# A change to a kernel

A Trainium2 kernel in Tile. Each change is traced through the code before it is run; then its result is given, and at the end why.

## The inputs

From the reference program:

~~~python
D_MODEL = 1024
BATCH = 1
SEQ = 512
DEPTH = 1
HEAD_DIM = 64
BLOCK = 128
N_META = 16
META_PAD = BLOCK - N_META
WINDOW = 128
ROPE_THETA = 10000.0
RMS_EPS = 1e-6
NEG_INF = -1e30
SWA_Q_HEADS = 16
SWA_KV_HEADS = 4
SWA_GROUP = SWA_Q_HEADS // SWA_KV_HEADS
SWA_WIDTH = SWA_Q_HEADS * HEAD_DIM
DIFF_HEADS = 8
DIFF_V_DIM = 2 * HEAD_DIM
DIFF_WIDTH = DIFF_HEADS * DIFF_V_DIM
D_FF = ((8 * D_MODEL // 3 + 255) // 256) * 256
QA_COLS = SWA_Q_HEADS * HEAD_DIM
KA_COLS = SWA_KV_HEADS * HEAD_DIM
VA_COLS = SWA_KV_HEADS * HEAD_DIM
QB_COLS = DIFF_HEADS * 2 * HEAD_DIM
KB_COLS = DIFF_HEADS * 2 * HEAD_DIM
VB_COLS = DIFF_WIDTH
GATE_COLS = 2 * D_MODEL
IN_COLS = QA_COLS + KA_COLS + VA_COLS + QB_COLS + KB_COLS + VB_COLS + GATE_COLS
kernel_name = "hybrid_swa_sink_diffattn_gated_encoder"
_drawn_inputs = setup_inputs
def setup_inputs(seed: int = 0) -> dict:
    key = jax.random.key(seed)
    ks = jax.random.split(key, 20)
    f32 = jnp.float32
    def nrm(k, shape, scale):
        return jax.random.normal(k, shape, f32) * scale
    def gain(k, shape):
        return 1.0 + 0.02 * jax.random.normal(k, shape, f32)
    return {
        "x": nrm(ks[0], (BATCH, SEQ, D_MODEL), 1.0),
        "meta_tokens": nrm(ks[1], (N_META, D_MODEL), 1.0),
        "pre_mix_gain": gain(ks[2], (DEPTH, D_MODEL)),
        "w_in": nrm(ks[3], (DEPTH, D_MODEL, IN_COLS), D_MODEL ** -0.5),
        "b_gate": nrm(ks[4], (DEPTH, GATE_COLS), 0.1),
        "attn_sink": nrm(ks[5], (DEPTH, SWA_Q_HEADS), 0.5),
        "lambda_q1": nrm(ks[6], (DEPTH, HEAD_DIM), 0.1),
        "lambda_k1": nrm(ks[7], (DEPTH, HEAD_DIM), 0.1),
        "lambda_q2": nrm(ks[8], (DEPTH, HEAD_DIM), 0.1),
        "lambda_k2": nrm(ks[9], (DEPTH, HEAD_DIM), 0.1),
        "diff_subln_gain": gain(ks[10], (DEPTH, DIFF_V_DIM)),
        "w_branch_swa": nrm(ks[11], (DEPTH, SWA_WIDTH, D_MODEL), SWA_WIDTH ** -0.5),
        "w_branch_diff": nrm(ks[12], (DEPTH, DIFF_WIDTH, D_MODEL), DIFF_WIDTH ** -0.5),
        "w_out": nrm(ks[13], (DEPTH, D_MODEL, D_MODEL), D_MODEL ** -0.5),
        "post_mix_gain": gain(ks[14], (DEPTH, D_MODEL)),
        "pre_ffn_gain": gain(ks[15], (DEPTH, D_MODEL)),
        "w_ffn_in": nrm(ks[16], (DEPTH, D_MODEL, 2 * D_FF), D_MODEL ** -0.5),
        "w_ffn_out": nrm(ks[17], (DEPTH, D_FF, D_MODEL), D_FF ** -0.5),
        "post_ffn_gain": gain(ks[18], (DEPTH, D_MODEL)),
    }
def setup_inputs(seed=0):
    import zlib
    import numpy as np
    out = dict(_drawn_inputs(seed))
    spreads = {}
    factors = {'attn_sink': 62.024,
     'lambda_k2': 8.0,
     'diff_subln_gain': 2.922,
     'post_mix_gain': 3.476,
     'pre_ffn_gain': 3.403,
     'post_ffn_gain': 17.949,
     'lambda_q1': 3.443}
    for name, (base, spread) in spreads.items():
        noise = np.random.default_rng([zlib.crc32(name.encode()), seed]).standard_normal(out[name].shape)
        drawn = base * np.exp(spread * noise) if base else spread * noise
        out[name] = __import__('jax').numpy.asarray(drawn.astype(out[name].dtype))
    for name, factor in factors.items():
        out[name] = (out[name] * factor).astype(out[name].dtype)
    return out
~~~

## The kernel

This version passes the check below. Parts that the changes do not touch are left out, as marked.

~~~python
from contextlib import ExitStack
import numpy as np
import concourse.bass as bass
import concourse.tile as tile
from concourse import mybir
F32 = mybir.dt.float32
F32R = mybir.dt.float32r
BF16 = mybir.dt.bfloat16
AF = mybir.ActivationFunctionType
ALU = mybir.AluOpType
AX = mybir.AxisListType
PSUM = bass.MemoryType.PSUM
P = 128
D = 1024
KT = D // P
NTOK = 512
NMETA = 16
EXT = NTOK + NMETA
HALF = EXT // 2
KX = EXT + NMETA
DFF = 2816
NFF = DFF // P
LAMBDA_INIT = 0.8 - 0.6 * 1.0
EPS = 1e-6
class Order:
# ... lines 26 to 36 left out
    def run(self, gens):
        st = [{"g": g, "r": 0.0, "c": None, "d": False} for g in gens]
        while True:
            moved = False
            if self.pend and self.pend[0][0] <= self.t:
                _, cost, fn = self.pend.pop(0)
# ... lines 43 to 46 left out
            for s in st:
# ... lines 48 to 54 left out
                if s["r"] > self.t:
                    nxt.append(s["r"])
# ... lines 57 to 75 left out
        self.tag, self.mk, self.tile, self.slot = tag, mk, None, None
# ... lines 77 to 85 left out
        self.deps, self.alloc, self.bufs, self.done, self.start = set(), [], [], None, None
class Plan:
    SLACK = {-1: 0.0, 0: 0.0, 1: 0.4, 2: 1.5, 3: 2.0, 4: 3.0, 5: 6.0, 6: 8.0, 7: 15.0}
    AFTER = dict(PE=0.22, ACT=0.07, DVE=0.07, POOL=0.12, SP=0.1)
    def __init__(self, tags):
        self.slots = {t: [0.0] * n for t, n in tags.items()}
        self.tasks, self.sigs, self.bufs, self.last = [], {}, [], {}
    def buf(self, tag=None, mk=None):
        b = Buf(tag, mk)
        self.bufs.append(b)
# ... lines 96 to 99 left out
        b.slot = self.slots[tag].index(0.0)
        self.slots[tag][b.slot] = None
        return b
    def ready(self, b, t):
        k = Task(-1, "SP", 0.0, None, 0, False, 0.0)
        k.start = k.done = t
        b.writers.append(k)
    def task(self, eng, cost, fn, r=(), w=(), dep=(), keep=(), on=(), sig=None, prio=9, port=False, land=0.0,
# ... lines 108 to 118 left out
        for b in set(list(r) + list(w) + list(keep)):
            if not b.users and b.tag is not None and b.slot is None:
                k.alloc.append(b)
            b.users.append(k)
            b.left += 1
            k.bufs.append(b)
        for b in w:
            b.writers.append(k)
        if chain is not None:
            if chain in self.last:
                k.deps.add(self.last[chain])
            self.last[chain] = k
        k.deps.discard(k)
        self.tasks.append(k)
        return k
    def run(self):
# ... lines 135 to 138 left out
        while any(todo.values()):
            best = None
            for e, ks in todo.items():
                cand = []
                for k in ks:
# ... lines 144 to 163 left out
                    cand.append((max(t, free[e], port if k.port else 0.0), due, k))
# ... lines 165 to 167 left out
                t, _, k = min((c for c in cand if c[0] <= t0 + 0.12), key=lambda c: (c[1], c[2].n))
# ... lines 169 to 175 left out
            if k.eng == "PE" and t > free["PE"]:
                self.idle.append((free["PE"], t - free["PE"], k))
# ... lines 178 to 186 left out
            k.fn()
            for b in k.bufs:
                b.left -= 1
                if not b.left and b.tag is not None:
                    self.slots[b.tag][b.slot] = max(u.done + (0.0 if u.eng == "PE" else 0.0) for u in b.users)
        self.end = max(k.done for k in self.tasks)
def encoder(ctx, tc, I, out, dbg=None):
    nc = tc.nc
    act, dve, pool, pe, sp = nc.scalar, nc.vector, nc.gpsimd, nc.tensor, nc.sync
    dbg = dbg or {}
    def dump(name, ap):
        if name in dbg:
            sp.dma_start(out=dbg[name], in_=ap)
    const = ctx.enter_context(tc.tile_pool(name="const", bufs=1))
    wp = ctx.enter_context(tc.tile_pool(name="wp", bufs=3))
    big = ctx.enter_context(tc.tile_pool(name="big", bufs=1))
    def sub_hi(lo, src, hi, eng=None):
        (eng or dve).tensor_tensor(out=lo, in0=src, in1=hi.bitcast(F32), op=ALU.subtract)
    def split(hi, lo, src, scale=None, eng=None):
        if scale is None:
            act.copy(out=hi, in_=src)
            sub_hi(lo, src, hi, eng)
        else:
            act.activation(out=hi, in_=src, func=AF.Copy, scale=scale)
            dve.scalar_tensor_tensor(out=lo, in0=src, scalar=scale, in1=hi.bitcast(F32),
                                     op0=ALU.mult, op1=ALU.subtract)
    nw = [0]
    def load_w(src, k=KT, dst=None):
        raw = wp.tile([P, k, D // k], F32, tag="wr", name="wr", bufs=RB)
        sp.dma_start(out=raw, in_=src.rearrange("p (k c) -> p k c", k=k))
        if dst is None:
            dst = [wp.tile([P, k, D // k], F32R, tag=t, name=t) for t in ("wh", "wl")]
# ... lines 219 to 237 stand in the diff
                k == 0, k == KT - 1)
            yield 3 * mm_t(c1 - c0), 0.0
    def proj(*a):
        for _ in proj_g(*a):
            pass
    def rsqrt_cols(pl, ss, n, scale, tag, extra=None, bufs=1):
        m = ss.shape[1]
        v, h, y, z = (pl.tile([P, m], F32, tag=tag + c, name=tag + c, bufs=bufs) for c in "vhyz")
        if extra is None:
            dve.tensor_scalar(out=v[:n], in0=ss, scalar1=scale, scalar2=EPS, op0=ALU.mult, op1=ALU.add)
        else:
            dve.scalar_tensor_tensor(out=v[:n], in0=ss, scalar=scale, in1=extra, op0=ALU.mult, op1=ALU.add)
        pool.tensor_tensor(out=y[:n], in0=v[:n], in1=mhalf[:n, 0:m], op=ALU.pow)
        dve.tensor_scalar(out=h[:n], in0=v[:n], scalar1=-0.5, scalar2=1.0, op0=ALU.mult, op1=ALU.mult)
        if m == 1:
            dve.scalar_tensor_tensor(out=z[:n], in0=y[:n], scalar=h[:n], in1=y[:n], op0=ALU.mult, op1=ALU.mult)
        else:
            dve.tensor_tensor(out=z[:n], in0=y[:n], in1=y[:n], op=ALU.mult)
            dve.tensor_tensor(out=z[:n], in0=z[:n], in1=h[:n], op=ALU.mult)
        dve.scalar_tensor_tensor(out=y[:n], in0=z[:n], scalar=1.5, in1=y[:n], op0=ALU.add, op1=ALU.mult)
# ... lines 258 to 265 stand in the diff
    g08 = const.tile([P, 1], F32, name="g08")
    nlam = const.tile([P, 1], F32, name="nlam")
    qsc = const.tile([P, 1], F32, name="qsc")
    mhalf = const.tile([P, 8], F32, name="mhalf")
    epsc = const.tile([P, 1], F32, name="epsc")
    mgain = vec[:, 0:8]
    low, sign = vec[:, 41:42], vec[:, 42:43]
    zero = const.tile([P, 256], F32, name="zero")
    NB = 8
    LAT = dict(norm=8.32)
    RB = 3
    RT = 5
    manual = tc.manual_schedule(engines={mybir.EngineType.PE})
    manual.__enter__()
    od = Order()
# ... lines 281 to 286 stand in the diff
    sd = []
    def s_one():
        return sap.tile([P, 512], F32, tag="Sw", name="Sw")
    def s_two(name):
        if not sd:
            swap.__exit__(None, None, None)
            sd.append(ctx.enter_context(tc.tile_pool(name="sd", bufs=1, space=PSUM)))
        return sd[0].tile([P, 2, 512], F32, tag="S", name=name)
    def pr_t(n=512):
        t = ps.tile([P, 512], F32, tag="pr", name="pr", bufs=3)
        return t[:, 0:n]
    def tr_t():
        return ps.tile([P, 512], F32, tag="tr", name="tr", bufs=2)
    start = tc.manual_schedule(engines={mybir.EngineType.DVE, mybir.EngineType.Activation, mybir.EngineType.SP})
    start.__enter__()
    warm = atp.tile([P, P], BF16, tag="rt", name="warm", bufs=RT)
    dve.memset(warm, 0.0)
    wps = ps.tile([P, 512], F32, tag="av", name="wps")
    for _ in range(60):
        pe.matmul(out=wps[:, 0:P], lhsT=warm, rhs=warm, start=True, stop=True)
    xh = big.tile([P, KT, EXT], F32R, tag="xh", name="xh")
    xl = big.tile([P, KT, EXT], F32R, tag="xl", name="xl")
    X = (xh, xl)
    xn = big.tile([P, 4, D], F32, tag="t1", name="xn")
    xm = big.tile([NMETA, D], F32, tag="oh", name="xm")
    sp.dma_start(out=vec, in_=I["vec"])
    xr = [zp.tile([P, 2, EXT], F32, tag="kk", name="xr", bufs=4) for _ in range(4)]
    def x_load(k):
        sp.dma_start(out=xr[k // 2][:, k % 2], in_=I["xT"][k])
    def x_split(k):
        r = xr[k // 2][:, k % 2]
        act.activation(out=xh[:, k, :], in_=r, func=AF.Copy, scale=mgain[:, k:k + 1])
        dve.scalar_tensor_tensor(out=xl[:, k, :], in0=r, scalar=mgain[:, k:k + 1],
                                 in1=xh[:, k, :].bitcast(F32), op0=ALU.mult, op1=ALU.subtract)
    def w_half(w, n, h):
        if h == 0:
            w.extend([wp.tile([P, KT, P], F32, tag="wr", name="wr", bufs=RB),
                      wp.tile([P, KT, P], F32R, tag="wh", name="wh"), wp.tile([P, KT, P], F32R, tag="wl", name="wl")])
        ks = slice(h * KT // 2, (h + 1) * KT // 2)
        sp.dma_start(out=w[0][:, ks], in_=I["w_in"][n].rearrange("p (k c) -> p k c", k=KT)[:, ks])
        split(w[1][:, ks], w[2][:, ks], w[0][:, ks])
# ... lines 328 to 339 left out
    wV = load_w(I["w_in"][2], dst=[atp.tile([P, KT, P], F32R, tag="p", name="wV", bufs=2) for _ in range(2)])
    wV2 = load_w(I["w_in"][3])
    for t in range(4):
        sp.dma_start(out=xn[:, t], in_=I["x"][t * P:(t + 1) * P])
    sp.dma_start(out=xm, in_=I["meta"])
    sp.dma_start(out=ident, in_=I["ident"])
    sp.dma_start(out=rot, in_=I["rot"])
# ... lines 347 to 351 left out
    onesf = atp.tile([P, P], F32, tag="rt", name="onesf", bufs=RT)
# ... lines 353 to 357 left out
    for k in range(KT):
        for hs, w in ((kA, wA), (kB, wB)):
            for s in range(2):
                cs = slice(s * HALF, (s + 1) * HALF)
                mm3(hs[s], (w[0][:, k, :], w[1][:, k, :]), (xh[:, k, cs], xl[:, k, cs]),
# ... lines 363 to 366 left out
    ss = const.tile([P, 5], F32, name="ss")
    pool.memset(ss, 1.0)
    for t in range(5):
        src, n = (xn[:, t], P) if t < 4 else (xm, NMETA)
        jk = atp.tile([P, D], BF16, tag="rt", name="jk", bufs=RT)
        if t % 2 == 0:
            act.activation(out=jk[:n], in_=src, func=AF.Square, accum_out=ss[:n, t:t + 1])
        else:
            dve.tensor_tensor_reduce(out=jk[:n], in0=src, in1=src, scale=1.0, scalar=0.0,
                                     op0=ALU.mult, op1=ALU.add, accum_out=ss[:n, t:t + 1])
    kraw = [atp.tile([P, EXT], F32, tag="q", name="kraw", bufs=8) for _ in range(2)]
    for s in range(2):
        cs = slice(s * HALF, (s + 1) * HALF)
        act.copy(out=kraw[0][:, cs], in_=kA[s])
        act.copy(out=kraw[1][:, cs], in_=kB[s])
    rst = rsqrt_cols(const, ss, P, 1.0 / D, "r0")
    rps = ps.tile([P, 512], F32, tag="av", name="rps")
    for t in range(4):
        rb = atp.tile([P, P], F32, tag="rt", name="rb", bufs=RT)
        dve.tensor_copy(out=rb, in_=rst[:, t:t + 1].broadcast_to([P, P]))
        pe.transpose(out=rps[:, t * P:(t + 1) * P], in_=rb, identity=ident)
    rb = atp.tile([P, P], F32, tag="rt", name="rb", bufs=RT)
    dve.tensor_copy(out=rb, in_=rst[:, 4:5].broadcast_to([P, P]))
    pe.transpose(out=Sw[1][:, 0:P], in_=rb, identity=ident)
    act.copy(out=rbc[:, NMETA:EXT], in_=rps)
    act.copy(out=rbc[:, 0:NMETA], in_=Sw[1][:, 0:NMETA])
    pool.tensor_scalar(out=hb, in0=vec[:, 8:24], scalar1=0.5, scalar2=1.0, op0=ALU.mult, op1=ALU.mult)
    pool.tensor_scalar(out=nsink, in0=vec[:, 24:40], scalar1=-1.0, scalar2=1.0, op0=ALU.mult, op1=ALU.mult)
    pool.tensor_scalar(out=g08, in0=vec[:, 40:41], scalar1=1.0 - LAMBDA_INIT, scalar2=1.0, op0=ALU.mult, op1=ALU.mult)
    lt = atp.tile([P, 4, 64], F32, tag="rt", name="lt", bufs=RT)
    sp.dma_start(out=lt, in_=I["lam"])
    lj = atp.tile([P, 2, 64], F32, tag="rt", name="lj", bufs=RT)
    ls = const.tile([P, 2], F32, name="ls")
    for c in range(2):
        dve.tensor_tensor_reduce(out=lj[:, c], in0=lt[:, 2 * c], in1=lt[:, 2 * c + 1], scale=1.0,
                                 scalar=0.0, op0=ALU.mult, op1=ALU.add, accum_out=ls[:, c:c + 1])
    act.activation(out=ls, in_=ls, func=AF.Exp)
    dve.tensor_tensor(out=nlam, in0=ls[:, 1:2], in1=ls[:, 0:1], op=ALU.subtract)
    dve.tensor_scalar(out=nlam, in0=nlam, scalar1=-LAMBDA_INIT, scalar2=None, op0=ALU.add)
    bd1 = atp.tile([P, 512], F32R, tag="rt", name="bdm", bufs=RT)
    for c in range(2):
        pool.tensor_copy(out=bd1[:, c * 256:(c + 1) * 256], in_=zero)
    mk1 = atp.tile([P, 416], F32, tag="rt", name="mk1", bufs=RT)
    mk2 = atp.tile([P, 400], F32, tag="rt", name="mk2", bufs=RT)
    sp.dma_start(out=mk1, in_=I["mask1"])
    sp.dma_start(out=mk2, in_=I["mask2"])
    start.__exit__(None, None, None)
    pl = Plan(dict(pr=3, tr=2, S=1, Sh=2, av=1, wr=RB, wh=3, wl=3, hl=1, kk=4, q=8, p=2, v=2, vm=2, ah=2, al=2,
                   ta=2, tb=1, vt=1, rt=RT, ma=3))
    T, buf = pl.task, pl.buf
    def sb(tag, shape, dt, name, n, pool_=None):
        return buf(tag, lambda: (pool_ or atp).tile(shape, dt, tag=tag, name=name, bufs=n))
    def bank(tag, n, name):
        return buf(tag, lambda: ps.tile([P, 512], F32, tag=tag, name=name, bufs=n))
    nfill = [0]
    def weights(src, dep=()):
        nfill[0] += 1
        pr_ = 50 + nfill[0]
        wr = sb("wr", [P, KT, P], F32, "wr", RB, wp)
        wh, wl = (sb(t, [P, KT, P], F32R, t, 3, wp) for t in ("wh", "wl"))
        T("SP", 0.35, lambda: sp.dma_start(out=wr.t, in_=src.rearrange("p (k c) -> p k c", k=KT)),
          w=[wr], dep=dep, prio=pr_, land=3.6 if nfill[0] > 3 else 0.3)
        T("ACT", 1.05, lambda: act.copy(out=wh.t, in_=wr.t), r=[wr], w=[wh], prio=pr_)
        if nfill[0] % 2:
            T("POOL", 2.65, lambda: sub_hi(wl.t, wr.t, wh.t, pool), r=[wr, wh], w=[wl], prio=pr_, port=True)
        else:
            T("DVE", 1.23, lambda: sub_hi(wl.t, wr.t, wh.t), r=[wr, wh], w=[wl], prio=pr_, port=True)
        return wh, wl
    def products(w, x, xb, c0, c1, dep=()):
        wh, wl = w
        pb = bank("pr", 3, "pr")
        for k in range(KT):
            T("PE", 3 * mm_t(c1 - c0),
              lambda k=k: mm3(pb.t[:, 0:c1 - c0], (wh.t[:, k, :], wl.t[:, k, :]),
                              (x[0][:, k, c0:c1], x[1][:, k, c0:c1]), k == 0, k == KT - 1),
              r=[wh, wl] + xb, w=[pb], dep=dep, prio=20 + nfill[0])
        return pb
    def rope_t(hl, pa, pb, c0, n, p0, o0, scale, more=False):
# ... lines 445 to 447 left out
        def half(t, src, i):
            dve.tensor_tensor(out=t.t[:, :, 0:n], in0=src.t[:, p0:p0 + n].unsqueeze(1).broadcast_to([P, 2, n]),
                              in1=rot[:, i:i + 2, c0:c0 + n], op=ALU.mult)
        def low(o, n):
            dve.scalar_tensor_tensor(out=hl.t[:, :, 1, o:o + n], in0=ta.t[:, :, 0:n], scalar=scale,
                                     in1=hl.t[:, :, 0, o:o + n].bitcast(F32), op0=ALU.mult, op1=ALU.subtract)
        def high(o, n):
            act.activation(out=hl.t[:, :, 0, o:o + n], in_=ta.t[:, :, 0:n], func=AF.Copy, scale=scale)
        T("DVE", 0.15 + 0.55 * m, lambda: half(ta, pa, 1), r=[pa, ROT], w=[ta], prio=3)
        T("DVE", 0.15 + 0.55 * m, lambda: half(tb, pb, 0), r=[pb, ROT], w=[tb], prio=3)
        T("POOL", 0.05 + 1.3 * m, lambda: pool.tensor_tensor(out=ta.t[:, :, 0:n], in0=ta.t[:, :, 0:n],
                                                             in1=tb.t[:, :, 0:n], op=ALU.add),
          r=[tb], w=[ta], prio=3, port=True)
        parts = [(o0, n, m)] + [(EXT, NMETA, 0.06)] * more
        for o, w, f in parts:
            T("ACT", 0.18 + 0.55 * f, lambda o=o, w=w: high(o, w), r=[ta], w=[hl], prio=3)
        for o, w, f in parts:
            T("DVE", 0.19 + 0.58 * f, lambda o=o, w=w: low(o, w), r=[ta], w=[hl], prio=3, port=True)
# ... lines 466 to 468 left out
    X_ = []
# ... lines 470 to 478 left out
        tr, tm = bank("tr", 2, "tr"), bank("tr", 2, "tr")
# ... lines 480 to 499 left out
        tr, tm = v_transposed(v_scaled(pv), rows=True)
# ... lines 501 to 512 left out
    oh = big.tile([P, KT, NTOK], F32R, tag="oh", name="oh")
    ol = big.tile([P, KT, NTOK], F32R, tag="ol", name="ol")
# ... lines 515 to 519 left out
        act.copy(out=aTm[:, c * 256:(c + 1) * 256], in_=zero)
# ... lines 521 to 531 left out
    hk = sb("hl", [P, 2, 2, KX], F32R, "hl", 1, zp)
# ... lines 533 to 535 left out
        K = sb("kk", [P, 2, KX], F32R, "KK", 4, zp)
# ... lines 537 to 546 left out
    QS, PT, HH = {}, {}, {}
# ... lines 548 to 551 left out
    def q_swa(g):
# ... lines 553 to 556 left out
        hl = sb("hl", [P, 2, 2, KX], F32R, "hl", 1, zp)
# ... lines 558 to 560 left out
        for hh in range(4):
            for i in range(2):
                for c in range(2):
                    b = 2 * c + i
                    move(lambda hh=hh, b=b: QS[g][hh].t[32 * b:32 * b + 32, 0:NTOK],
                         lambda hh=hh, i=i, c=c: hl.t[32 * hh:32 * hh + 32, i, c, 0:NTOK], [hl], [QS[g][hh]])
    def s_swa(u):
# ... lines 568 to 578 left out
        for hh in range(4):
            h = 4 * g + hh
            S = buf("Sh")
# ... lines 582 to 601 left out
    def t_swa(u):
# ... lines 603 to 609 left out
            tm, w, pm = bank("tr", 2, "tr"), sb("ma", [P, P], F32R, "ma", 3), sb("ma", [P, 4, 2, NMETA], F32, "pm", 3)
# ... lines 611 to 624 left out
        for n, (o, kb) in enumerate(keys):
# ... lines 626 to 630 left out
            ah, al = sb("ah", [P, 512], F32R, "ah", 2), sb("al", [P, 512], F32R, "al", 2)
# ... lines 632 to 662 left out
    def qk(h):
# ... lines 664 to 667 left out
        hl = sb("hl", [P, 2, 2, KX], F32R, "hl", 1, zp)
        for s in range(2):
            c0 = s * HALF
# ... lines 671 to 674 left out
            K = sb("kk", [P, 2, EXT], F32R, "Kd", 4, zp)
# ... lines 676 to 687 left out
    def vd(h):
# ... lines 689 to 693 left out
        tr, tm = v_transposed(vt, dep)
        V = sb("v", [P, 2, 4, P], F32R, "Vd", 2)
# ... lines 696 to 702 left out
    def s_diff(h):
# ... lines 704 to 708 left out
        A = [buf() for _ in range(4)]
        nm, den, rc = (small([2, 4], n) for n in ("nm", "den", "rc"))
        hd["S"] = []
        for c in range(2):
            for i in range(4):
                S = buf("S", lambda: s_two("Sd"))
# ... lines 715 to 719 left out
                hd["S"].append(T("PE", 0.12 + 4 * mm_t(HALF), prod, r=[Q[c], K[c]], w=[S], prio=1))
                one = slice(i, i + 1)
                p, pw, kp = ((lambda: pp[1].t), [pp[1]], []) if c else (a[i], [A[i]], [pp[0] if i == 3 else pa])
                T("DVE", 0.71, lambda S=S, c=c, one=one: dve.tensor_reduce(
                    out=nm.t[:, c, one], in_=S.t[:, :, 0:HALF], axis=AX.XY, op=ALU.min), r=[S], w=[], sig=("n", h, c, i),
                  prio=0)
                T("ACT", 0.9, lambda S=S, c=c, one=one, p=p: act.activation(
                    out=p().rearrange("p (a b) -> p a b", a=2), in_=S.t[:, :, 0:HALF], func=AF.Exp, scale=-1.0,
                    bias=nm.t[:, c, one], accum_out=den.t[:, c, one]), r=[S], w=pw, keep=kp, on=[("n", h, c, i)], prio=0)
                T("DVE", 0.17, lambda c=c, one=one: dve.reciprocal(out=rc.t[:, c, one], in_=den.t[:, c, one]),
                  r=pw, sig=("r", h, c, i), prio=0)
                if c == 0:
                    T("POOL", 0.78, lambda p=p, one=one: pool.tensor_scalar(
                        out=p(), in0=p(), scalar1=rc.t[:, 0, one], scalar2=1.0, op0=ALU.mult, op1=ALU.mult),
                      w=pw, keep=kp, on=[("r", h, c, i)], prio=2, port=True)
                else:
                    T("DVE", 0.16, lambda one=one: dve.tensor_tensor(out=rc.t[:, 1, one], in0=rc.t[:, 1, one], in1=nlam,
                                                                    op=ALU.mult), on=[("r", h, c, i)],
                      sig=("m", h, i), prio=0, port=True)
                    T("DVE", 0.77, lambda p=p, i=i, one=one: dve.scalar_tensor_tensor(
                        out=a[i](), in0=p(), scalar=rc.t[:, 1, one], in1=a[i](), op0=ALU.mult, op1=ALU.add),
                      r=pw, w=[A[i]], keep=[pp[0] if i == 3 else pa], on=[("m", h, i)], prio=0, port=True)
        hd["a"], hd["A"], hd["keep"] = a, A, [pa, pp[0]]
    lnx, dd, results, B1 = [], [], [], []
    def t_diff(h):
        hd = heads[h]
        a, A, V, m = hd["a"], hd["A"], hd["V"], hd["m"]
        O = bank("av", 1, "Od")
        hd["Av"] = []
        for kb in range(5):
            kk = P if kb < 4 else NMETA
            o = NMETA + kb * P if kb < 4 else 0
            tr = bank("tr", 2, "tr")
            def trans(o=o, kk=kk, tr=tr):
                for i in range(4):
                    pe.transpose(out=tr.t[0:kk, i * P:(i + 1) * P], in_=a[i]()[:, o:o + kk], identity=ident)
            T("PE", 0.5, trans, r=A, w=[tr], keep=hd["keep"], prio=0, chain="tr")
            if kb == 4:
                split_t(lambda: aTm[0:16, :], lambda: aTm[64:80, :], lambda: tr.t[0:16, :], [tr], AM, AM, 0.58, chain="ah")
                T("ACT", 0.58, lambda: act.copy(out=aTm[32:48, :], in_=tr.t[0:16, :]), r=[tr], w=[AM], prio=1)
                hd["Av"].append(T("PE", mm_t(512), lambda: pe.matmul(out=O.t, lhsT=m.t, rhs=aTm, start=False, stop=True),
                                  r=[AM, m], w=[O], prio=0))
                continue
            ah, al = sb("ah", [P, 512], F32R, "dah", 2), sb("al", [P, 512], F32R, "dal", 2)
            split_t(lambda ah=ah: ah.t, lambda al=al: al.t, lambda tr=tr: tr.t, [tr], ah, al, chain="ah")
            def high(kb=kb, ah=ah):
                for x in range(2):
                    pe.matmul(out=O.t, lhsT=V.t[:, x, kb], rhs=ah.t, start=(kb == 0 and x == 0), stop=False)
            hd["Av"].append(T("PE", 2 * mm_t(512), high, r=[ah, V], w=[O], prio=0))
            hd["Av"].append(T("PE", mm_t(512), lambda kb=kb, al=al: pe.matmul(
                out=O.t, lhsT=V.t[:, 0, kb], rhs=al.t, start=False, stop=False), r=[al, V], w=[O], prio=0))
        rt = lambda nm_, dt=F32: sb("rt", [P, 512], dt, nm_, RT)
        ob, sq, sh, sl = rt("ob"), rt("sq"), rt("sh", F32R), rt("sl", F32R)
        T("ACT", 0.59, lambda: act.copy(out=ob.t, in_=O.t), r=[O], w=[ob], prio=0)
        T("ACT", 0.61, lambda: act.activation(out=sq.t, in_=O.t, func=AF.Square), r=[O], w=[sq], prio=0)
        T("ACT", 0.63, lambda: act.copy(out=sh.t, in_=sq.t), r=[sq], w=[sh], prio=2)
        T("DVE", 0.69, lambda: sub_hi(sl.t, sq.t, sh.t), r=[sq, sh], w=[sl], prio=2, port=True)
# ... lines 777 to 787 left out
        T("ACT", 0.63, lambda: lnx.append(act.activation(out=y.t, in_=y.t, func=AF.Exp, scale=-0.5)), w=[y], prio=4)
        T("ACT", 0.63, lambda: act.activation(out=z.t, in_=y.t, func=AF.Square), r=[y], w=[z], prio=4)
        T("DVE", 0.69, lambda: dve.scalar_tensor_tensor(out=z.t, in0=z.t, scalar=-0.5, in1=v.t, op0=ALU.mult, op1=ALU.mult),
          r=[v], w=[z], prio=5, port=True)
        T("DVE", 0.69, lambda: dve.scalar_tensor_tensor(out=y.t, in0=z.t, scalar=1.5, in1=y.t, op0=ALU.add, op1=ALU.mult),
          r=[z], w=[y], prio=5, port=True)
        T("DVE", 0.75, lambda: dve.scalar_tensor_tensor(out=ob.t, in0=ob.t, scalar=g08, in1=y.t, op0=ALU.mult, op1=ALU.mult),
          r=[y], w=[ob], prio=5, port=True)
        def hi():
            if not dd:
                dd.append(big.tile([P, KT, NTOK], F32R, tag="oh", name="dh"))
                dd.append(big.tile([P, KT, NTOK], F32R, tag="ol", name="dl"))
            act.copy(out=dd[0][:, h, :], in_=ob.t)
        D_ = buf()
        results.append(T("ACT", 0.62, hi, r=[ob], w=[D_], prio=5))
        T("DVE", 0.69, lambda: sub_hi(dd[1][:, h, :], ob.t, dd[0][:, h, :]), r=[ob, D_], w=[D_], prio=5, port=True)
# ... lines 804 to 809 left out
    def b1(j):
        pb = products(weights(I["w_bs"][j], Ttr[14][-1:]), (oh, ol), OH, 0, NTOK)
        B1.append(T("DVE", 0.69, lambda: dve.scalar_tensor_tensor(out=t1[:, j, :], in0=t1[:, j, :], scalar=1.0, in1=pb.t,
                                                                  op0=ALU.add, op1=ALU.mult),
                    r=[pb], w=[T1[j]], prio=4))
    def gate2(js, tag, n, early, dep):
        z = sb(tag, [P, len(js), NTOK], F32, "z2", n, zp)
        for x, j in enumerate(js):
            pg = products(weights(I["w_in"][44 + j], early), X, X_, NMETA, EXT, dep)
            def ev(x=x, j=j, pg=pg):
                z2[j] = z.t[:, x, :]
                dve.tensor_tensor(out=z2[j], in0=pg.t, in1=rbc[:, NMETA:EXT], op=ALU.mult)
            T("DVE", 0.69, ev, r=[pg], w=[], keep=[z], prio=4)
    v_swa(PV)
    v_swa([products(w3, X, X_, h * HALF, (h + 1) * HALF) for h in range(2)])
# ... lines 825 to 835 left out
    for c in range(2):
        T("ACT", 0.36, lambda c=c: act.copy(out=aTm[:, c * 256:(c + 1) * 256], in_=zero), w=[AM], prio=2)
# ... lines 838 to 845 left out
    for h in range(8):
        if h < 7:
            s_diff(h + 1)
        for _ in range((4, 3, 0, 1, 0, 0, 0, 0)[h]):
# ... lines 850 to 859 left out
    S6 = heads[6]["S"]
    gate2((4, 5), "kk", 4, S6[1:2], S6[5:6])
    gate2((6, 7), "kk", 4, S6[3:4], S6[5:6])
    gate2((0, 1, 2, 3), "hl", 1, S6[7:8], [heads[7]["moved"]])
    with tc.manual_schedule(engines={mybir.EngineType.DVE, mybir.EngineType.Activation, mybir.EngineType.SP,
                                     mybir.EngineType.Pool}):
        pl.run()
    dh, dl = dd
    dump("odiff", dh.bitcast(F32))
    for j in range(KT):
        behind(act.activation(out=z2[j], in_=z2[j], func=AF.Tanh, scale=0.5, bias=hb[:, 8 + j:9 + j]), lnx[-1:])
    mh = big.tile([P, KT, NTOK], F32R, tag="xh", name="mh")
    ml = big.tile([P, KT, NTOK], F32R, tag="xl", name="ml")
    at.__exit__(None, None, None)
    tl = ctx.enter_context(tc.tile_pool(name="tl", bufs=1))
    def bd_products(b, ks):
        for k in ks:
            mm3(b[1], (b[0][0][:, k, :], b[0][1][:, k, :]), (dh[:, k, :], dl[:, k, :]), k == 0, k == KT - 1)
    first = [(load_w(I["w_bd"][j]), pr_t()) for j in range(2)]
    for b in first:
        bd_products(b, range(KT - 1))
    for j in range(KT):
        b = first[j] if j < 2 else (load_w(I["w_bd"][j]), pr_t())
        bd_products(b, range(KT - 1 if j < 2 else 0, KT))
        pb = b[1]
        dve.scalar_tensor_tensor(out=z2[j], in0=z2[j], scalar=1.0, in1=pb, op0=ALU.add, op1=ALU.mult)
        dve.tensor_tensor(out=t1[:, j, :], in0=t1[:, j, :], in1=z2[j], op=ALU.add)
        split(mh[:, j, :], ml[:, j, :], t1[:, j, :], scale=0.5)
    dump("mh", mh.bitcast(F32))
    nb = {"acc": 0, "wk": 0}
    def acc_t():
        n = nb["acc"] % 4
        nb["acc"] += 1
        if n < 2:
            return tr_t()
        if n == 2:
            nb["S"] = s_two("acc")
        return nb["S"][:, n - 2]
# ... lines 898 to 910 stand in the diff
            wts[0] = load_w(I["w_out"][0], k=2)
# ... lines 912 to 918 stand in the diff
        ts = slice(t * P, (t + 1) * P)
        for s in range(2):
            mm3(accs[t][s], (mh[:, k, ts], ml[:, k, ts]), (wts[k][0][:, s], wts[k][1][:, s]), first, last)
    mid = Order()
    for k in range(KT):
        wout(k)
    def m_out():
        accs[0], accs[1] = [acc_t(), acc_t()], [acc_t(), acc_t()]
        for k in range(KT):
            for t in range(2):
                out_step(t, k, k == 0, k == KT - 1)
                if k == KT - 1:
                    mid.flag(("acc", t))
            yield 2.6, 0.0
        for t in (2, 3):
            accs[t] = [wk_t(), wk_t()]
            for k in range(KT):
                out_step(t, k, k == 0, k == KT - 1)
                yield 1.3, 0.0
            mid.flag(("acc", t))
        for c0, c1 in ((0, 256), (256, 512)):
# ... lines 940 to 959 stand in the diff
            for s in range(2):
                cs = slice(s * 512, (s + 1) * 512)
                dve.scalar_tensor_tensor(out=h2[:, t, cs], in0=acc[s], scalar=r, in1=gb[0][:, cs],
# ... lines 963 to 969 stand in the diff
            dve.scalar_tensor_tensor(out=u, in0=h2[:, t], scalar=r2, in1=gb[1], op0=ALU.mult, op1=ALU.mult)
            yield 0.0, LAT["norm"]
            for s in range(2):
                tr = tr_t()
                for k in range(4):
                    pe.transpose(out=tr[:, k * P:(k + 1) * P], in_=u[:, (4 * s + k) * P:(4 * s + k + 1) * P],
                                 identity=ident)
# ... lines 977 to 995 stand in the diff
        wu = load_w(I["w_fi"][NFF + j])
        pg, pu = wk_t()[:, 0:n], wk_t()[:, 0:n]
        yield from proj_g(pg, wg, U, c0, c1)
# ... lines 999 to 1014 stand in the diff
        def step(t, c, w):
# ... lines 1016 to 1033 stand in the diff
                dve.tensor_scalar(out=fo[:, 0, t:t + 1], in0=fo[:, 0, t:t + 1], scalar1=1.0 / D, scalar2=EPS,
                                  op0=ALU.mult, op1=ALU.add)
                continue
            r = rsqrt_cols(tl, fo[:, 1, t:t + 1], P, 1.0 / D, "r3", extra=fo[:, 0, t:t + 1], bufs=2)
            dve.tensor_tensor(out=f[:, t, cs], in0=acc[t], in1=gb[2][:, cs], op=ALU.mult)
            for x in range(2):
                cx = slice(x * 512, (x + 1) * 512)
                dve.scalar_tensor_tensor(out=f[:, t, cx], in0=f[:, t, cx], scalar=r, in1=h2[:, t, cx],
                                         op0=ALU.mult, op1=ALU.add)
                sp.dma_start(out=out[t * P:(t + 1) * P, cx], in_=f[:, t, cx])
    manual.__exit__(None, None, None)
def _tiles(w, cols):
    w = w[:, cols].reshape(KT, P, -1, P)
    return np.ascontiguousarray(w.transpose(2, 1, 0, 3)).reshape(-1, P, D)
def _in_cols():
    ar = np.arange
    a0, ka, va, qb, kb, vb, g = 0, 1024, 1280, 1536, 2560, 3584, 4608
    c = [np.concatenate([ka + 64 * h + 32 * x + ar(32) for h in range(4)]) for x in range(2)]
    c += [va + ar(128), va + 128 + ar(128)]
    for gq in range(4):
        for x in range(2):
            c.append(np.concatenate([a0 + 64 * (4 * gq + h) + 32 * x + ar(32) for h in range(4)]))
    for h in range(8):
        for x in range(2):
            c.append(np.concatenate([b + 128 * h + 64 * cc + 32 * x + ar(32) for b in (qb, kb) for cc in range(2)]))
        c.append(vb + 128 * h + ar(128))
    c.append(g + ar(2048))
    return np.concatenate(c)
def prepare(**a):
    a = {k: np.asarray(v) for k, v in a.items()}
    x, meta = a["x"][0], a["meta_tokens"]
    f = np.ascontiguousarray
    d = {}
    d["xT"] = f(np.concatenate([meta, x], 0).T).reshape(KT, P, EXT)
    d["x"], d["meta"] = f(x), f(meta)
    d["w_in"] = _tiles(a["w_in"][0], _in_cols())
    allc = np.arange(D)
    d["w_bs"] = _tiles(a["w_branch_swa"][0], allc)
    d["w_bd"] = _tiles(a["w_branch_diff"][0], allc)
    d["w_out"] = f(a["w_out"][0]).reshape(KT, P, D)
    d["w_fi"] = _tiles(a["w_ffn_in"][0], np.arange(2 * DFF))
    fo = a["w_ffn_out"][0].reshape(NFF // 2, 2, P, 2, 512)
    d["w_fo"] = f(fo.transpose(3, 0, 2, 1, 4)).reshape(NFF, P, D)
# ... lines 1077 to 1082 left out
    d["gains"] = f(np.broadcast_to(np.stack([a[n][0] for n in ("post_mix_gain", "pre_ffn_gain", "post_ffn_gain")]),
                                   (P, 3, D)))
    inv = (10000.0 ** (-np.arange(0, 64, 2) / 64)).astype(np.float32)
    ang = (np.arange(EXT, dtype=np.float32)[None, :] * inv[:, None]).astype(np.float32)
    cs, sn = (np.tile(fn(ang), (4, 1)).astype(np.float32) for fn in (np.cos, np.sin))
    d["rot"] = f(np.stack([-sn, cs, sn], 1))
    d["ident"] = np.eye(P, dtype=np.float32)
    q, k = np.arange(P)[:, None], np.arange(P)[None, :]
    big = np.float32(1e30)
    L = np.where(k >= q, 0, big).astype(np.float32)
    R = np.where(k <= q, 0, big).astype(np.float32)
# ... lines 1094 to 1097 left out
def build(nc, arrays, tile_mod, dbg_shapes=()):
    I = {}
    for n, v in arrays.items():
        I[n] = nc.dram_tensor(f"in_{n}_dram", v.shape, mybir.dt.from_np(v.dtype), kind="ExternalInput").ap()
    out = nc.dram_tensor("out_0_dram", (NTOK, D), F32, kind="ExternalOutput").ap()
    dbg = {n: nc.dram_tensor(f"dbg_{n}", s, F32, kind="ExternalOutput").ap() for n, s in dbg_shapes}
    with tile_mod.TileContext(nc, schedule_with_timeline_sim=True) as tc:
        with ExitStack() as ctx:
            encoder(ctx, tc, I, out, dbg)
def kernel(**inputs):
# ... lines 1108 to 1114 left out
    return r.results[0]["out_0_dram"].reshape(1, NTOK, D)
~~~

## The check

Each version is built for the chip and then run in the instruction-level simulator with its race detector on. The run must end, and the outputs must be finite and agree with the reference within bounds. A version can fail by a data race, a semaphore race, a deadlock, NaN or inf, wrong values, a read of memory that it has not written, or a refusal by the build. The simulator fills memory that was never written with NaN and refuses most reads of bytes that still belong to an earlier tile. Tile gives a tile its slot at its first write; tiles of one tag take their slots in the order in which the code first writes them, while other ready work may be reordered; a deadlock over slots is found when the kernel is built.

## Change 1, to the kernel above

~~~diff
--- before.py
+++ after.py
@@ -219,19 +219,19 @@
         wh, wl = dst
         act.copy(out=wh, in_=raw)
         nw[0] += 1
-        cut = 3 * k // 4 if 4 <= nw[0] < 52 else 0
+        cut = 3 * k // 4 if 4 <= nw[0] < 18 else 0
         if cut:
             sub_hi(wl[:, 0:cut], raw[:, 0:cut], wh[:, 0:cut], pool)
         sub_hi(wl[:, cut:], raw[:, cut:], wh[:, cut:])
         return wh, wl
     def mm_t(n):
         return max(0.109, n / 2400.0 + 0.0135)
-    def mm3(ps, a, b, first, last):
+    def mm3(ps, a, b, first, last, **more):
         ah, al = a
         bh, bl = b
-        pe.matmul(out=ps, lhsT=ah, rhs=bh, start=first, stop=False)
-        pe.matmul(out=ps, lhsT=ah, rhs=bl, start=False, stop=False)
-        pe.matmul(out=ps, lhsT=al, rhs=bh, start=False, stop=last)
+        pe.matmul(out=ps, lhsT=ah, rhs=bh, start=first, stop=False, **more)
+        pe.matmul(out=ps, lhsT=ah, rhs=bl, start=False, stop=False, **more)
+        pe.matmul(out=ps, lhsT=al, rhs=bh, start=False, stop=last, **more)
     def proj_g(ps, w, x, c0, c1):
         for k in range(KT):
             mm3(ps, (w[0][:, k, :], w[1][:, k, :]), (x[0][:, k, c0:c1], x[1][:, k, c0:c1]),
@@ -258,8 +258,6 @@
         return y
     ident = const.tile([P, P], F32, name="ident")
     ones = const.tile([P, P], F32R, name="ones")
-    rot = const.tile([P, 3, EXT], F32, name="rot")
-    rbc = const.tile([P, EXT], F32, name="rbc")
     vec = const.tile([P, 8 + 16 + 16 + 3], F32, name="vec")
     hb = const.tile([P, 16], F32, name="hb")
     nsink = const.tile([P, 16], F32, name="nsink")
@@ -281,6 +279,8 @@
     zp = ctx.enter_context(tc.tile_pool(name="zp", bufs=1))
     at = tc.tile_pool(name="at", bufs=1)
     atp = at.__enter__()
+    rot = atp.tile([P, 3, EXT], F32, name="rot")
+    rbc = atp.tile([P, EXT], F32, name="rbc")
     ps = ctx.enter_context(tc.tile_pool(name="ps", bufs=1, space=PSUM))
     swap = tc.tile_pool(name="sa", bufs=2, space=PSUM)
     sap = swap.__enter__()
@@ -898,13 +898,17 @@
     def wk_t():
         nb["wk"] += 1
         return pr_t() if nb["wk"] % 4 else ps.tile([P, 512], F32, tag="av", name="wk")
-    gb = [zp.tile([P, D], F32, tag="kk", name="gb", bufs=4) for n in range(3)]
+    gb = [zp.tile([P, D], F32, tag="kk", name="gb", bufs=4) for n in range(2)]
     xrow = zp.tile([P, 2, D], F32, tag="hl", name="xrow")
     h2 = big.tile([P, 4, D], F32, tag="t1", name="h2")
     uh = big.tile([P, KT, NTOK], F32R, tag="oh", name="uh")
     ul = big.tile([P, KT, NTOK], F32R, tag="ol", name="ul")
     U = (uh, ul)
-    wo = [tl.tile([P, KT - 1, 2, 512], F32R, tag="hy%d" % c, name="wo") for c in range(2)]
+    def two(tag, n, name):
+        return tl.tile([P, 2, 512], F32R, tag=tag, name=name, bufs=n)
+    woh = tl.tile([P, 16, 512], F32R, tag="T", name="woh").rearrange("p (k s) c -> p k s c", s=2)
+    wol = [two("sx", 4, "wol") if k < 4 else two("hr", 3, "wol") for k in range(KT - 1)]
+    uT = []
     wts = {}
     def wout(k):
         if k == 0:
@@ -912,7 +916,7 @@
             return
         raw = wp.tile([P, 2, 512], F32, tag="wr", name="wr", bufs=RB)
         sp.dma_start(out=raw, in_=I["w_out"][k].rearrange("p (k c) -> p k c", k=2))
-        wts[k] = wo[0][:, k - 1], wo[1][:, k - 1]
+        wts[k] = woh[:, k - 1], wol[k - 1]
         split(*wts[k], raw)
     accs = {}
     def out_step(t, k, first, last):
@@ -940,20 +944,20 @@
             yield mid.after(("u", c0 // P), ("u", c0 // P + 1), lat=1.5)
             for j in range(NSPLIT):
                 yield from ffn_in(j, c0, c1)
-        for j in range(NSPLIT, NFF):
+        for j in range(NSPLIT, NPLAIN):
             yield from ffn_in(j, 0, NTOK)
     def m_norm():
         for t in range(4):
             yield mid.after(("acc", t))
             acc = accs[t]
             if t == 0:
-                for n in range(3):
+                for n in range(2):
                     sp.dma_start(out=gb[n], in_=I["gains"][:, n])
             xn = xrow[:, t % 2]
             sp.dma_start(out=xn, in_=I["x"][t * P:(t + 1) * P])
             sq2 = tl.tile([P, 2], F32, tag="sq2", name="sq2", bufs=2)
             for s in range(2):
-                jk = tl.tile([P, D], BF16, tag="jk", name="jk2", bufs=2)
+                jk = tl.tile([P, D], BF16, tag="up", name="jk2", bufs=2)
                 act.activation(out=jk[:, 0:512], in_=acc[s], func=AF.Square, accum_out=sq2[:, s:s + 1])
             dve.tensor_tensor(out=sq2[:, 0:1], in0=sq2[:, 0:1], in1=sq2[:, 1:2], op=ALU.add)
             r = rsqrt_cols(tl, sq2[:, 0:1], P, 1.0 / D, "r1", bufs=2)
@@ -963,7 +967,7 @@
                                          op0=ALU.mult, op1=ALU.mult)
                 dve.tensor_tensor(out=h2[:, t, cs], in0=h2[:, t, cs], in1=xn[:, cs], op=ALU.add)
             s3 = tl.tile([P, 1], F32, tag="s3", name="s3", bufs=2)
-            jk = tl.tile([P, D], BF16, tag="jk", name="jk3", bufs=2)
+            jk = tl.tile([P, D], BF16, tag="up", name="jk3", bufs=2)
             act.activation(out=jk, in_=h2[:, t], func=AF.Square, accum_out=s3)
             r2 = rsqrt_cols(tl, s3, P, 1.0 / D, "r2", bufs=2)
             u = xn
@@ -977,19 +981,23 @@
                 trv = tr.rearrange("p (k t) -> p k t", k=4)
                 ts = slice(t * P, (t + 1) * P)
                 split(uh[:, 4 * s:4 * s + 4, ts], ul[:, 4 * s:4 * s + 4, ts], trv)
+                if not uT:
+                    uT.extend(zp.tile([P, 4, 256], F32, tag="kk", name="uT", bufs=4) for _ in range(2))
+                if t == 2 and s == 0:
+                    x = big.tile([P, KT, 256], F32, tag="xl", name="uT")
+                    uT.extend([x[:, 0:4], x[:, 4:8]])
+                act.copy(out=uT[s + t // 2 * 2][:, :, t % 2 * P:(t % 2 + 1) * P], in_=trv)
                 yield 0.44, 0.0
             mid.flag(("u", t))
-    hx = []
-    hy = []
     NSPLIT = 3
-    def hid(c, j):
-        if j < KT:
-            if not hx:
-                hx.extend(big.tile([P, KT, NTOK], F32R, tag=n, name="hx") for n in ("xh", "xl"))
-            return hx[c][:, j, :]
-        if not hy:
-            hy.extend(tl.tile([P, NFF - KT, NTOK], F32R, tag="hy%d" % n, name="hy") for n in range(2))
-        return hy[c][:, j - KT, :]
+    NPLAIN = 5
+    hf = {}
+    def hid(j):
+        x = j // KT if j < 2 * KT else 2 + (j - 2 * KT) // 2
+        if x not in hf:
+            hf[x] = (big.tile([P, KT, NTOK], F32, tag=("xh", "xl")[x], name="hid") if x < 2 else
+                     tl.tile([P, 2, 512], F32, tag="hr", name="hid", bufs=3))
+        return hf[x][:, j - KT * x if x < 2 else j % 2, :]
     def ffn_in(j, c0, c1):
         n = c1 - c0
         wg = load_w(I["w_fi"][j])
@@ -999,16 +1007,114 @@
         yield from proj_g(pu, wu, U, c0, c1)
         sg = tl.tile([P, NTOK], F32, tag="sg", name="sg", bufs=2)[:, 0:n]
         act.activation(out=sg, in_=pg, func=AF.Silu)
-        dve.tensor_tensor(out=sg, in0=sg, in1=pu, op=ALU.mult)
-        split(hid(0, j)[:, c0:c1], hid(1, j)[:, c0:c1], sg)
+        dve.tensor_tensor(out=hid(j)[:, c0:c1], in0=sg, in1=pu, op=ALU.mult)
     mid.run([m_norm(), m_out()])
+    TM = tl.tile([P, 4, 2, 4, 256], F32R, tag="T", name="TM")
+    B11, B21, B12, B22 = uT
+    def combine(i, x, y, op):
+        t = tl.tile([P, 4, 256], F32, tag="sx", name="tf", bufs=4)
+        dve.tensor_tensor(out=t, in0=x, in1=y, op=op)
+        split(TM[:, i, 0], TM[:, i, 1], t)
+        return t
+    t1_ = combine(0, B12, B11, ALU.subtract)
+    t2_ = combine(1, B22, t1_, ALU.subtract)
+    combine(2, B22, B12, ALU.subtract)
+    combine(3, B21, t2_, ALU.subtract)
+    def u_part(k, c):
+        return [x[:, 4 * k:4 * k + 4, 256 * c:256 * c + 256] for x in U]
+    RHS = [u_part(0, 0), u_part(1, 0), u_part(1, 1), *((TM[:, i, 0], TM[:, i, 1]) for i in (3, 0, 1, 2))]
+    nx = [0]
+    def pair():
+        nx[0] += 1
+        return zp.tile([P, 2, 512], F32R, tag="kk", name="sx", bufs=4) if nx[0] % 2 else two("sx", 4, "sx")
+    def prep(j):
+        g = wp.tile([P, KT, P], F32, tag="wr", name="wg", bufs=RB)
+        u = wp.tile([P, KT, P], F32, tag=("wh", "wl")[j % 2], name="wu")
+        for t, n in ((g, j), (u, NFF + j)):
+            sp.dma_start(out=t, in_=I["w_fi"][n].rearrange("p (k c) -> p k c", k=KT))
+        g = g.rearrange("p k c -> p (k c)")
+        u = u.rearrange("p k c -> p (k c)")
+        gh, gl = (wp.tile([P, D], F32R, tag=t, name=t) for t in ("wh", "wl"))
+        act.copy(out=gh, in_=g)
+        S = zp.tile([P, 4, 512], F32, tag="hl", name="S")
+        g1, g2, u1, u2 = g[:, 0:512], g[:, 512:], u[:, 0:512], u[:, 512:]
+        dve.tensor_tensor(out=S[:, 0], in0=u1, in1=u2, op=ALU.add)
+        dve.tensor_tensor(out=S[:, 1], in0=S[:, 0], in1=g1, op=ALU.subtract)
+        sub_hi(gl, g, gh)
+        dve.tensor_tensor(out=S[:, 2], in0=g1, in1=u1, op=ALU.subtract)
+        dve.tensor_tensor(out=S[:, 3], in0=g2, in1=S[:, 1], op=ALU.subtract)
+        ha, la, uu, hb_, lb = (pair() for _ in range(5))
+        split(ha, la, S[:, 0:2])
+        split(uu[:, 0], uu[:, 1], u2)
+        split(hb_, lb, S[:, 2:4])
+        return [(gh[:, 0:512], gl[:, 0:512]), (gh[:, 512:], gl[:, 512:]), (hb_[:, 1], lb[:, 1]), (uu[:, 0], uu[:, 1]),
+                (ha[:, 0], la[:, 0]), (ha[:, 1], la[:, 1]), (hb_[:, 0], lb[:, 0])]
+    def product(o, n, lhs, first=True):
+        lhs, rhs = [x.rearrange("p (k c) -> p k c", k=4) for x in lhs[n - 1]], RHS[n - 1]
+        for k in range(4):
+            mm3(o, (lhs[0][:, k], lhs[1][:, k]), (rhs[0][:, k], rhs[1][:, k]), first and k == 0, k == 3,
+                skip_group_check=not first)
+    def finish(j, w, X_, ZW, s12, up):
+        product(ZW[:, 256:512], 3, w, first=False)
+        sg = tl.tile([P, NTOK], F32, tag="sg", name="sg", bufs=2)
+        dve.tensor_tensor(out=sg, in0=ZW, in1=s12, op=ALU.add)
+        act.activation(out=sg, in_=sg, func=AF.Silu)
+        dve.tensor_tensor(out=hid(j), in0=sg, in1=up, op=ALU.mult)
+    prev = None
+    w = prep(NPLAIN)
+    for j in range(NPLAIN, NFF):
+        nw_ = prep(j + 1) if j + 1 < NFF else None
+        X2, ZW = wk_t()[:, 0:256], wk_t()
+        s12 = tl.tile([P, 512], F32, tag="s12", name="s12", bufs=2)
+        up = tl.tile([P, 512], F32, tag="up", name="up", bufs=2)
+        u3 = tl.tile([P, 256], F32, tag="u3", name="u3", bufs=2)
+        product(X2, 1, w)
+        act.copy(out=s12[:, 0:256], in_=X2)
+        product(ZW[:, 0:256], 2, w)
+        if prev:
+            product(prev[2], 4, prev[1], first=False)
+            act.copy(out=prev[5][:, 0:256], in_=prev[2])
+        product(X2, 6, w, first=False)
+        act.copy(out=s12[:, 256:512], in_=X2)
+        product(ZW[:, 256:512], 5, w)
+        if prev:
+            finish(*prev)
+        product(X2, 7, w, first=False)
+        act.copy(out=u3, in_=X2)
+        dve.tensor_tensor(out=up[:, 256:512], in0=ZW[:, 256:512], in1=u3, op=ALU.add)
+        prev = (j, w, X2, ZW, s12, up)
+        w = nw_
+    product(prev[2], 4, prev[1], first=False)
+    act.copy(out=prev[5][:, 0:256], in_=prev[2])
+    finish(*prev)
+    gb.append(zp.tile([P, D], F32, tag="kk", name="gb", bufs=4))
+    sp.dma_start(out=gb[2], in_=I["gains"][:, 2])
+    CS = [8, 9, 0, 1, 2, 3, 4, 5, 6, 7, 10]
+    hs_ = {}
+    def hid_split(k):
+        if k >= 2 * KT:
+            x = k // 2
+            if x not in hs_:
+                hs_[x] = zp.tile([P, 2, 512], F32R, tag="kk", name="hl", bufs=4)
+            y = "A" if x < 10 else "B"
+            if y not in hs_:
+                hs_[y] = zp.tile([P, 4, 512], F32R, tag="hl", name="hh") if y == "A" else two("sx", 4, "hh")
+            h, l = hs_[y][:, k - 16 if y == "A" else k - 20, :], hs_[x][:, k % 2, :]
+        else:
+            x = ("oh", "ol")[k // KT]
+            if x not in hs_:
+                hs_[x] = big.tile([P, KT, 512], F32R, tag=x, name="hl")
+            if "T" not in hs_:
+                hs_["T"] = tl.tile([P, 16, 512], F32R, tag="T", name="hh")
+            h, l = hs_["T"][:, k, :], hs_[x][:, k % KT, :]
+        split(h, l, hid(k))
+        return h, l
+    H = {}
     fo = tl.tile([P, 2, 4], F32, name="fo")
-    f = big.tile([P, 4, D], F32, tag="oh", name="f")
     NC = NFF // 2
     NT = 2
     for s in range(2):
         cs = slice(s * 512, (s + 1) * 512)
-        xw = big.tile([P, 4, 2, 512], F32R, tag="ol", name="xw")
         acc = [acc_t() if s == 0 else wk_t() for _ in range(4)]
         if s == 0:
             acc = [acc[2], acc[0], acc[1], acc[3]]
@@ -1016,18 +1122,28 @@
             ts = slice(t * P, (t + 1) * P)
             for k2 in range(2):
                 k = 2 * c + k2
-                mm3(acc[t], (hid(0, k)[:, ts], hid(1, k)[:, ts]), (w[0][:, k2], w[1][:, k2]),
-                    k == 0, k == NFF - 1)
-        for c in range(NC - NT):
+                mm3(acc[t], (H[k][0][:, ts], H[k][1][:, ts]), (w[0][:, k2], w[1][:, k2]),
+                    c == CS[0] and k2 == 0, c == CS[-1] and k2 == 1)
+        def parts(c):
+            if s == 0:
+                for k in (2 * c, 2 * c + 1):
+                    H[k] = hid_split(k)
+        for c in CS[:NC - NT]:
             w = load_w(I["w_fo"][s * NC + c], k=2)
+            parts(c)
             for t in range(4):
                 step(t, c, w)
+        xw = big.tile([P, 4, 2, 512], F32R, tag="xl", name="xw")
         last = [(c, load_w(I["w_fo"][s * NC + c], k=2, dst=(xw[:, 2 * n], xw[:, 2 * n + 1])))
-                for n, c in enumerate(range(NC - NT, NC))]
+                for n, c in enumerate(CS[NC - NT:])]
+        for c in CS[NC - NT:]:
+            parts(c)
+        if s == 0:
+            f = big.tile([P, 4, D], F32, tag="xh", name="f")
         for t in range(4):
             for c, w in last:
                 step(t, c, w)
-            jk = tl.tile([P, D], BF16, tag="jk", name="jk4", bufs=2)
+            jk = tl.tile([P, D], BF16, tag="up", name="jk4", bufs=2)
             act.activation(out=jk[:, 0:512], in_=acc[t], func=AF.Square, accum_out=fo[:, s, t:t + 1])
             if s == 0:
                 dve.tensor_tensor(out=f[:, t, cs], in0=acc[t], in1=gb[2][:, cs], op=ALU.mult)
~~~

### Trace

1. Hunks in diff order.
 - `load_w`: Pool share ends at call 18. `mm3` forwards `**more`.
 - `rot`, `rbc` move from `const` to `atp`.
 - `gb` shrinks to 2 tiles (`kk`). `wo` becomes `woh` (tag `T`) and `wol` (`sx` x4, `hr` x3).
 - `m_norm`: `jk` uses tag `up`. New `uT` tiles are two in `kk` and two halves of one `xl` tile.
 - `hid` holds plain F32 in `xh`, `xl`, `hr`. `ffn_in` covers j 0..4.
 - New `TM`, `combine`, `prep`, `product`, `finish`: a seven-product scheme for j 5..21.
 - `hid_split` splits the hidden values for the final product. Chunk order is `CS`, `xw` moves to `xl`, `f` to `xh`.

2. Does `rot` or `rbc` outlive `atp`? Their printed uses are the rope, the early copies and `gate2`'s `ev`. All run inside `pl.run()`, before `at.__exit__`. Both are written after `atp` is entered. This closes on the printed lines.

3. Algebra. With A11=g1, A12=g2, A21=u1, A22=u2, `S` holds S1=u1+u2, S2=S1-g1, S3=g1-u1, S4=g2-S2. `uT[s + t // 2 * 2]` gives uT0 = k-half 0, tokens 0..255; uT1 = k-half 1, same tokens; uT2 and uT3 hold tokens 256..511. So `B11, B21, B12, B22 = uT` is correct. T1=B12-B11, T2=B22-T1, T3=B22-B12, and slot 3 is B21-T2. `RHS` picks B11, B21, B22, slot 3, T1, T2, T3. The returned lhs list is g1, g2, S4, u2, S1, S2, S3. Hence:
 - C11 = M1+M2
 - C12 = M1+M6+M5+M3
 - C21 = M1+M6+M7+M4
 - C22 = M1+M6+M7+M5
 These reduce to the true blocks; M4's sign is already inside B21-T2.

4. Do the accumulations deliver those sums? For one j, `X2` receives products 1, 6, 7, then 4 in the next trip. `s12[:, 0:256]` copies M1, `s12[:, 256:512]` copies M1+M6, `u3` copies M1+M6+M7, and `up[:, 0:256]` copies the value after product 4. `ZW[:, 0:256]` is M2. `ZW[:, 256:512]` is M5 when added to `u3`, and M5+M3 only after `finish` in the next trip. `sg` is therefore C11|C12 and `up` is C21|C22. After the last trip, product 4, the copy and `finish` are repeated explicitly, so j=21 is complete.

5. Written bits. Product 5 starts with `start=True` in the bank where M2 lies. The Trainium skill (PSUM page) says a first matmul clears the bank's bits but not its data. M2 receives no later add, so it survives. Product 3 adds where product 5 set the bits. `X2` sees one start, and nothing else starts in its bank. `skip_group_check=not first` covers the reopened groups. No wrong sum here.

6. Banks. `wk_t` gives `av` for each fourth call and `pr` (3 slots) otherwise, so any four successive tiles are four banks. A trip takes two tiles and keeps the previous two. `finish(j-1)` is in trip j, before trip j+1's first write. Readers and re-adders of a bank are ordered by Tile's dependences on the tile.

7. Slots in `kk` and `sx` with `pair()`. prep(5) takes kk: ha, uu, lb; sx: la, hb_. prep(6) takes sx: ha, uu, lb; kk: la, hb_. Two preps want five in each tag of four. Is that a cycle? The fifth kk tile (hb_ of 6) waits for ha of 5, freed by products 5 and 6 of j=5. Those need only prep(5). prep(7)'s ha waits for uu of 5, freed by product 4 in trip 6, which follows products 1 and 2 of 6 and needs only gh and gl of 6. prep(7)'s uu waits for la of 6, freed by product 5 in trip 6, behind product 6 of 6, both needing ha and la of 6, already placed. In sx, lb of 6 waits for la of 5; la of 7 waits for ha of 6, freed by the same product 5. The middle trips repeat this. Only PE order is fixed, so blocked ACT or DVE writes let the `s12` copies go ahead. No cycle.

8. `wh` and `wl`, three slots each: u uses `wl` for odd j, `wh` for even. At the peak, gh(j), u(j+1), gh(j+1) fill three. u is freed inside its own prep. `wr` is freed the same way, and `S` in `hl` follows `xrow`.

9. `uT` in `xl` waits for `ml`, read by all `out_step` calls. At t=2 its `act.copy` could stand ahead of the t=3 steps. Would PE be held? The t=2 transposes use two `tr` banks freed by t=1, and t=3 transposes wait for the ("acc", 3) flag, after all steps. PE never needs that copy before finishing the steps. Closed.

10. `xw` takes `xl` while `hid` 14 and 15 are still unread: its first write is coded before `parts(7)`. The splits for 14, 15, 20, 21 write `T`, `ol`, `kk` and `sx`, none dependent on `xw`. The two raw loads hold two of three `wr` slots, unused by the splits. ACT is not in manual order here, so the splits free `xl` and the `xw` copies follow. The matmuls reading `xw` come later. No cycle, though it is the tightest place.

11. Final chunks. `CS` names 0..10 once each; start is c=8, k2=0, stop is c=10, k2=1, and `last` is 7 and 10. kk holds gb[2] plus hs_ 8, 9, 10: four. `A` indices are 0..3, `B` 0..1. `T` (hh) follows `TM`, `oh` and `ol` follow `uh`, `ul`, all read earlier. `f` follows hid 0..7, read by then.

12. Space. Old tl large tiles: 57344+4096+4096=65536. New: 32768+16384+12288+4096+4096+4096+2048=75776. Growth is 10240, less 6336+2112=8448 from `const`: net 1792. Fixed pools: wp 36864, big 49152+33792=82944, zp 17408+8704=26112, sum 145920. With 75776, about 928 of small tl tiles at 32 bytes each and about 2700 of const, roughly 225300 bytes against 229376 active. The same sum for the passing kernel is near 223500, above the skill's 208 KiB usable figure, so that reserve evidently does not bind here. About 4 KiB of the active bytes stay. `atp` grows by 8448 to something near `tl`'s size, with parts unseen.

13. Operands. Every new DVE `tensor_tensor` has at most one PSUM input, and no Pool instruction touches PSUM. Matmul outputs are 256 or 512 columns in one bank. Hi/lo pairs are F32R as before, so the scheme adds only mild rounding.

14. Weighing: sums, bits, banks and slot order close. The riskiest access is `xw` in `xl` ahead of the last `hid` reads, closed by `split(h, l, hid(k))` having no need of `xw`. The residual risk is space or slot order in the build. The forecast is a pass.

Verdict before the run: it passes the check (chance of passing: 77 in 100).

### Result

The version passed the check. It also gave the right result on a Trainium2 chip.

## Why change 1 passed

A near version deadlocked:

~~~text
DeadlockException: Deadlock detected!
Tile uT_6525 (needed by I-6526, InstTensorCopy from kernel.py::986) is waiting for a slot of tag 'xl' of pool 'big' (bufs=1); all of that tag's slots are held by ml_5999.
Tile wh_6799 (needed by I-6801, InstTensorCopy from kernel.py::220) is waiting for a slot of tag 'wh' (without tag= or offset=, a tile's tag is its name) of pool 'wp' (bufs=3); all of that tag's slots are held by wh_6675, wh_6682, wh_6792.
Tile wr_6940 (needed by I-6941, InstDMACopy from kernel.py::216) is waiting for a slot of tag 'wr' (without tag= or offset=, a tile's tag is its name) of pool 'wp' (bufs=3); all of that tag's slots are held by wr_6797, wr_6857, wr_6864.
[cut]
~~~

From that version to this one (the hunks that bear on the fault; 10 others are left out):

~~~diff
--- before.py
+++ after.py
@@ -983,6 +983,9 @@
                 split(uh[:, 4 * s:4 * s + 4, ts], ul[:, 4 * s:4 * s + 4, ts], trv)
                 if not uT:
-                    uT.append(big.tile([P, KT, NTOK], F32, tag="xl", name="uT"))
-                act.copy(out=uT[0][:, 4 * s:4 * s + 4, ts], in_=trv)
+                    uT.extend(zp.tile([P, 4, 256], F32, tag="kk", name="uT", bufs=4) for _ in range(2))
+                if t == 2 and s == 0:
+                    x = big.tile([P, KT, 256], F32, tag="xl", name="uT")
+                    uT.extend([x[:, 0:4], x[:, 4:8]])
+                act.copy(out=uT[s + t // 2 * 2][:, :, t % 2 * P:(t % 2 + 1) * P], in_=trv)
                 yield 0.44, 0.0
             mid.flag(("u", t))
~~~

The weakest place is the first write of `uT` in tag `xl` while `ml` is still needed. The near version wrote `uT[0]` with its single `xl` slot at t=0, s=0. `ml` is the previous holder, and `out_step` reads it for tokens 2 and 3 long after.

The message names that pair: `uT_6525` waits, all slots held by `ml_5999`. The likely closing edge is this. The blocked `act.copy` is a reader of a `tr` bank; only two exist, so later transposes, standing in the fixed PE order before the last `out_step` calls, cannot get a bank. The message does not name that edge; the `wh` and `wr` lines look like loads queued behind it.

This version puts t=0 and t=1 in two `kk` tiles, which with `gb[0]` and `gb[1]` fill four slots. `xl` is first taken under `if t == 2 and s == 0:`. The two groups of four transposes of t=2 fit the two `tr` banks, and those of t=3 wait for `mid.after(("acc", t))`, flagged after the last read of `ml`. No PE instruction ahead of that read needs the blocked copy. The slot-at-first-write rule comes from the check's text and the fixed PE order from `manual_schedule` in the code; the message gives only the tile and its holder. The near version reached no chip.

The trace in hindsight. The decisive step is 9: it names `uT` behind `ml` and closes it with the two `tr` banks and the ("acc", 3) flag. The near version has the same banks and flag, but its blocked copies begin at t=0, where the transposes of t=1 still need a bank. One sentence of step 2 is false: the early load of `rot` and the `act.copy` writes of `rbc` run in the start section, before `pl.run()`, not inside it. They still come after `atp` is entered and before `at.__exit__`, so its conclusion stands. Step 14 ranks `xw` ahead of it as the riskiest access, though the near run shows `uT` was the place that broke. Recounts agree: five tiles each in `kk` and `sx` over two preps, 75776 bytes in `tl`, net growth 1792. Step 12 rests on the unseen rest of `atp`; the pass settles that space doubt for the build. The chip run gave the right result, so the bit rule of step 5 also held there.

To carry over. When a new tile takes over a one-slot tag inside interleaved generators under a fixed PE order, check whether its blocked first write is also the reader that frees a PSUM bank which PE needs before the old tile's last read.
